# A change to a kernel

A Trainium2 kernel in raw Bass. Each change is traced through the code before it is run; then its result is given, and at the end why.

## The inputs

From the reference program:

~~~python
D_MODEL = 1024
BATCH = 1
SEQ = 256
DEPTH = 2
MEM_LEN = 256
A_HEADS = 4
A_HEAD_DIM = 64
A_WIDTH = A_HEADS * A_HEAD_DIM
CHUNK = 128
MLA_HEADS = 8
MLA_NOPE = 64
MLA_ROPE = 32
MLA_V = 64
Q_LORA = 256
KV_LORA = 128
MLA_WIDTH = MLA_HEADS * MLA_V
Q_BLOCK = 128
ROPE_BASE = 10000.0
C_WIDTH = 256
CONV_W = 3
D_WIDTH = 256
POOL_WINDOWS = (2, 4, 8, 16)
D_GROUP = D_WIDTH // len(POOL_WINDOWS)
MIX_WIDTH = A_WIDTH + MLA_WIDTH + C_WIDTH + D_WIDTH
P_A = 2 * A_WIDTH
P_B = Q_LORA + KV_LORA + MLA_ROPE
P_C = 3 * C_WIDTH
P_D = D_WIDTH
P_IN = P_A + P_B + P_C + P_D
X_HEADS = 4
X_HEAD_DIM = D_MODEL // X_HEADS
N_EXPERTS = 16
N_GROUPS = 4
EXPERTS_PER_GROUP = N_EXPERTS // N_GROUPS
TOP_K = 2
D_FF_EXPERT = 256
ALPHA = (2 * DEPTH) ** 0.25
BETA = (8 * DEPTH) ** -0.25
EPS = 1e-6
kernel_name = "hybrid_headgroup_deepnorm_moe_trunk"
~~~

The reference program's inputs, by name, type and shape:

~~~text
x: float32 [1, 256, 1024]
mem: float32 [1, 256, 1024]
positions: int32 [1, 256]
w_in: float32 [2, 1024, 1952]
gmlp_v_norm_g: float32 [2, 256]
gmlp_w_s: float32 [2, 4, 128, 128]
gmlp_b_s: float32 [2, 4, 128]
mla_q_norm_g: float32 [2, 256]
mla_w_uq: float32 [2, 256, 768]
mla_kv_norm_g: float32 [2, 128]
mla_w_ukv: float32 [2, 128, 1024]
conv_w: float32 [2, 3, 256]
pool_w: float32 [2, 4, 64, 64]
pool_scale: float32 [2, 256]
w_out: float32 [2, 1280, 1024]
ln1_g: float32 [2, 1024]
ln1_b: float32 [2, 1024]
xattn_wq: float32 [2, 1024, 1024]
xattn_wk: float32 [2, 1024, 1024]
xattn_wv: float32 [2, 1024, 1024]
xattn_wo: float32 [2, 1024, 1024]
ln2_g: float32 [2, 1024]
ln2_b: float32 [2, 1024]
router_w: float32 [1024, 16]
router_b: float32 [16]
moe_w_gate: float32 [2, 16, 1024, 256]
moe_w_up: float32 [2, 16, 1024, 256]
moe_w_down: float32 [2, 16, 256, 1024]
ln3_g: float32 [2, 1024]
ln3_b: float32 [2, 1024]
~~~

## The kernel

This version passes the check below. Parts that the changes do not touch are left out, as marked.

~~~python
from contextlib import ExitStack
import numpy as np
import concourse.bass as bass
from concourse import mybir
F32 = mybir.dt.float32
F32R = mybir.dt.float32r
BF16 = mybir.dt.bfloat16
I32 = mybir.dt.int32
ALU = mybir.AluOpType
ACT = mybir.ActivationFunctionType
AX_X = mybir.AxisListType.X
P = 128
# ... lines 13 to 21 left out
EPS = 1e-6
# ... lines 23 to 32 left out
RAW_SLOTS = 6
SPLIT_SLOTS = 2
EXPERT_SLOTS = 64
TILE_SLOTS = 32
# ... lines 37 to 44 left out
U_Q = U_V + 4
U_O = U_Q + 4
U_MOE = U_O + 4
# ... lines 48 to 73 left out
def hybrid_trunk_kernel(nc, x, mem, positions, w_in, gmlp_v_norm_g, gmlp_w_s, gmlp_b_s, mla_q_norm_g,
# ... lines 75 to 77 left out
    _, SEQ, D = x.shape
    DEPTH = w_in.shape[0]
    E = router_w.shape[1]
    T = SEQ // P
    DC = D // P
# ... lines 83 to 93 left out
    SLOT = [u % RAW_SLOTS for u in range(U_MOE)] + [m % RING for m in range(3 * E)]
    SPLIT_AT = [u % SPLIT_SLOTS for u in range(U_O + 2)] + [SPLIT_SLOTS, U_O % SPLIT_SLOTS]
    USERS = [[u for u in range(UNITS) if SLOT[u] == k] for k in range(RING)]
    JOBS = ring_jobs()
# ... lines 98 to 100 left out
    ACT_LAYER = sum(by == "act" for _, by in JOBS)
    DVE_LAYER = sum(by == "dve" for _, by in JOBS)
    MISC_LAYER = sum(n not in unit_jobs for n, _ in JOBS)
    PRO = 1
    def emptied(name, l):
        i = INDEX[name]
        by = JOBS[i][1]
        n = sum(b == by for _, b in JOBS[:i + 1])
        return (l * ACT_LAYER + n) if by == "act" else (l * DVE_LAYER + n + PRO)
    def misc_done(name, l):
        return l * MISC_LAYER + sum(n not in unit_jobs for n, _ in JOBS[:INDEX[name] + 1]) + PRO
    def used(u, l):
# ... lines 113 to 124 stand in the diff
    with ExitStack() as ctx:
        def sb(name, shape, dt=F32):
            return ctx.enter_context(nc.sbuf_tensor(name, shape, dt))
        def sem(name):
            return ctx.enter_context(nc.semaphore(name))
# ... lines 130 to 134 left out
        X = sb("X", [P, T, D])
# ... lines 136 to 139 left out
        xT = x_slots[:, 0, :, :]
        mem_kT = sb("mem_kT", [P, T * D])
# ... lines 142 to 144 left out
        ln_w = sb("ln_w", [P, 2, D])
# ... lines 146 to 174 left out
        lv = sb("lv", [P, T])
        lr = sb("lr", [P, T])
        minus_mean = sb("minus_mean", [P, 1])
        neg_mean = sb("neg_mean", [P, T])
        shift = sb("shift", [P, T])
        ln2_cols = sb("ln2_cols", [P, 2, DEPTH, DC])
        about_mean = sb("about_mean", [P, 1])
        gates = sb("gates", [P, T, E])
        half_gates = sb("half_gates", [P, T, PAIRS, 4], F32R)
        before = sb("before", [P, P])
# ... lines 185 to 187 left out
        fits = sb("fits", [P, 1], I32)
# ... lines 189 to 191 left out
        arena = sb("arena", [P, 12656])
        def rounded(name, off, *shape):
            return nc.alloc_sbuf_tensor_at(name, [P, *shape], F32R, offset=ARENA + 4 * off)
        def at(off, *shape):
            n = int(np.prod(shape))
            v = arena[:, off:off + n]
            if len(shape) == 2:
                v = v.rearrange("p (a b) -> p a b", a=shape[0])
            return v
# ... lines 201 to 221 left out
        lent = at(10096, 2048)
# ... lines 223 to 227 left out
        passed = at(0, D)
# ... lines 229 to 234 left out
        xv = at(2048, T, D)
        qT = at(4096, DC, SEQ)
        xprobs = at(6144, 4, 512)
        xprobsT = at(8192, 2, 512)
        gbc = at(0, E, SEQ)
        m_th = at(4096, 512)
# ... lines 241 to 246 stand in the diff
        xn_lo = rounded("xn_lo", 0, T, DC, P)
        z = at(6144, T, D)
        ln2_w = [nc.alloc_sbuf_tensor_at(f"ln2_w{i}", [P, D], F32, offset=Y_HI + 4 * YC * SEQ * i)[:] for i in range(2)]
        s_t = at(4096, 2, FF)
        s_th = wsT[:].rearrange("p a b -> p (a b)").rearrange("p (a b) -> p a b", a=2)
        h_t = at(4608, 2, FF)
        to_token = rounded("to_token", 6000, PAIRS, SEQ)
        x_third = at(8048, DC, SEQ)
        ang = at(2048, 4, SEQ)
        pos_i = at(3072, SEQ)
        ring = ctx.enter_context(nc.psum_tensor("ring", [P, 4, 512], F32))
        quad = ctx.enter_context(nc.psum_tensor("quad", [P, 4, 512], F32))
        def bank(name):
            return ring[:, INDEX[name] % 4, :]
# ... lines 261 to 286 left out
        unit_used = sem("unit_used")
# ... lines 288 to 300 left out
        const_full = sem("const_full")
        small_full = sem("small_full")
# ... lines 303 to 308 stand in the diff
        dense_x = sem("dense_x")
        dense_turned = sem("dense_turned")
# ... lines 311 to 313 left out
        ln_sum = sem("ln_sum")
        ln_stats = sem("ln_stats")
# ... lines 316 to 337 left out
        xn_hi_done = sem("xn_hi_done")
        xn_lo_done = sem("xn_lo_done")
# ... lines 340 to 357 left out
        moe_tanh = sem("moe_tanh")
        h_ready = sem("h_ready")
# ... lines 360 to 365 stand in the diff
        def up_unit(e):
            return U_MOE + MOE.index(("u", e))
        def down_unit(e):
            return U_MOE + MOE.index(("d", e))
# ... lines 370 to 382 left out
        KV_PIECES = ((slice(0, 160), slice(0, 160)), (slice(160, 176), slice(144, 160)), (slice(176, 192), slice(128, 144)))
# ... lines 384 to 387 left out
        def _(sp):
            def load(u, l, src, shape):
                before_me = [v for v in USERS[SLOT[u]] if v < u]
                if SLOT[u] > LENT and not before_me:
                    sp.wait_ge(unit_used, used(U_O + 2, l))
                elif SLOT[u] == LENT and not before_me:
                    sp.wait_ge(misc_ready, misc_done("cs3", l))
                elif SLOT[u] >= RAW_SLOTS and not before_me:
                    last = max(v for v in range(U_MOE) if SPLIT_AT[v] == (SLOT[u] - RAW_SLOTS) // 2)
                    sp.wait_ge(unit_used, used(last, l))
                elif before_me and before_me[-1] < U_MOE:
                    sp.wait_ge(split_done, split(before_me[-1], l))
                elif before_me:
                    sp.wait_ge(unit_used, used(before_me[-1], l))
                elif l:
                    sp.wait_ge(unit_used, used(USERS[SLOT[u]][-1], l - 1))
                sp.sem_inc(sp_passed, 1)
                n = int(np.prod(shape))
                dst = slot_view(u)[:, 0:n].rearrange("p (a b) -> p a b", a=shape[0])
                sp.dma_start(dst, src).then_inc(raw_full[SLOT[u]], 16)
# ... lines 408 to 415 left out
            def load_positions():
                with nc.allow_non_contiguous_dma(reason="small vectors, one element a partition"):
                    sp.dma_start(pos_i.bitcast(I32), positions[0].partition_broadcast(P)).then_inc(pre_full, 16)
                    sp.dma_start(freq[:, 0:1], rope_freq.rearrange("(p a) -> p a", a=1)).then_inc(pre_full, 16)
                    sp.dma_start(freq[:, 1:2], rope_sign.rearrange("(p a) -> p a", a=1)).then_inc(pre_full, 16)
            for l in range(DEPTH):
# ... lines 422 to 427 left out
                if l == 0:
                    sp.dma_start(rw[:], router_w.rearrange("(p c) e -> p c e", c=DC)).then_inc(rw_full, 16)
                for i in range(K_EARLY):
                    load(K_UNITS[i], l, by_columns(xattn_wk[l], 256 * i, 256), (DC, 256))
                for i, (c0, n) in enumerate(OUT_CHUNKS):
                    src = w_out[l, c0 * P:(c0 + n) * P, :].rearrange("(c p) n -> p c n", p=P)
                    load(U_OUT + i, l, src, (n, D))
                for i in range(K_EARLY, 4):
                    load(K_UNITS[i], l, by_columns(xattn_wk[l], 256 * i, 256), (DC, 256))
                for i in range(4):
                    load(U_V + i, l, xattn_wv[l].rearrange("(p c) n -> p c n", c=DC)[:, 2 * i:2 * i + 2, :], (2, D))
                for i in range(4):
                    load(U_Q + i, l, by_columns(xattn_wq[l], 256 * i, 256), (DC, 256))
                for i in range(4):
                    src = xattn_wo[l, 2 * i * P:(2 * i + 2) * P, :].rearrange("(c p) n -> p c n", p=P)
                    load(U_O + i, l, src, (2, D))
                for m, (what, e) in enumerate(MOE):
# ... lines 445 to 452 stand in the diff
            nc.gpsimd.memset(ident[:], 0.0)
            nc.gpsimd.memset(causal[:], 0.0)
# ... lines 455 to 464 left out
            for t in range(T):
                nc.gpsimd.iota(slots[:, t, :], pattern=[[1, EXPERT_SLOTS]], base=-P - TILE_SLOTS * t,
# ... lines 467 to 486 left out
            def load_lent(l):
                if l:
                    for k in (LENT + 1, LENT):
                        pool.wait_ge(unit_used, used(USERS[k][-1], l - 1))
                pool.dma_start(wuq_in, mla_w_uq[l].rearrange("(c p) n -> p c n", p=P)).then_inc(small_full, 16)
                pool.dma_start(mem_in, mem[0].rearrange("(t p) d -> p t d", p=P)).then_inc(mem_full, 16)
            pool.wait_ge(raw_full[2], 16)
# ... lines 494 to 502 stand in the diff
                def load_ln(g, b, n):
                    if n:
                        pool.wait_ge(ln_read, 2 * T * n)
                    pool.dma_start(ln_w[:, 0, :], g.partition_broadcast(P)).then_inc(ln_full, 16)
# ... lines 507 to 517 stand in the diff
                        if i == 1:
                            pool.drain()
                            nc.gpsimd.tensor_tensor(shift[:, t:t + 1], neg_mean[:, t:t + 1], lr[:, t:t + 1],
                                                    ALU.mult).then_inc(shift_ready, 1)
# ... lines 522 to 524 left out
                pool.wait_ge(vms_ready, l + 1)
                nc.gpsimd.tensor_tensor(vrs[:], vms[:], minus_half[:, 0:2], ALU.pow).then_inc(vrs_ready, 1)
                pool.wait_ge(small_full, SMALL_LAYER * (l + 1))
# ... lines 528 to 533 stand in the diff
                pool.wait_ge(unit_used, used(U_O + 3, l))
                pool.dma_start(ln2_w[0], ln2_g[l].partition_broadcast(P)).then_inc(ln2_full, 16)
                pool.dma_start(ln2_w[1], ln2_b[l].partition_broadcast(P)).then_inc(ln2_full, 16)
                if l + 1 < DEPTH:
                    load_small(l + 1)
                ln_power(2)
                if l + 1 < DEPTH:
                    load_lent(l + 1)
        @block.scalar
        def _(act):
            def slot_free(u, l):
                if SPLIT_AT[u] == SPLIT_SLOTS:
                    act.wait_ge(unit_used, used(U_Q + 3, l))
                elif u >= SPLIT_SLOTS:
                    act.wait_ge(unit_used, used(max(v for v in range(u) if SPLIT_AT[v] == SPLIT_AT[u]), l))
                elif l:
                    act.wait_ge(unit_used, used(max(USERS[RAW_SLOTS + 2 * u + i][-1] for i in range(2)), l - 1))
            def hi_half(u, l, n, a):
# ... lines 552 to 555 left out
                nc.scalar.copy(unit_slot(u, 0, n)[:, s], raw[:, SLOT[u], s]).then_inc(hi_done, 1)
# ... lines 557 to 567 left out
            def move(name, l, dst, src, scale=1.0, unit=None):
                if unit is None:
                    act.wait_ge(misc_ready, misc_done(name, l))
                else:
                    act.wait_ge(unit_used, used(unit, l))
                nc.scalar.activation(dst, src, ACT.Copy, scale=scale).then_inc(act_emptied, 1)
            def x_high(name, l, x_hi=x_hi):
                for j in range(4):
                    act.wait_ge(misc_ready, misc_done(f"{name}{j}", l))
                    t, c = j // 2, 4 * (j % 2)
                    nc.scalar.copy(x_hi[:, c:c + 4, t * P:(t + 1) * P],
                                   bank(f"{name}{j}").rearrange("p (a b) -> p a b", a=4)).then_inc(xhi_done, 1)
            def exps(h, l):
# ... lines 581 to 583 left out
                p = bank(f"s{h}")
                nc.scalar.activation(probs[:, h % 4, 0:128], p[:, 0:128], ACT.Exp, bias=smax[:, h, 0:1],
                                     accum_out=ssum[:, h, 0:1])
                nc.scalar.activation(probs[:, h % 4, 128:384], p[:, 128:384], ACT.Exp, bias=smax[:, h, 1:2],
                                     accum_out=ssum[:, h, 1:2])
                act.drain().then_inc(act_emptied, 1)
            def probs_t(h, l):
                if h >= 2:
                    act.wait_ge(misc_ready, misc_done(f"pv{h // 2 - 1}", l))
                move(f"pt{h}", l, probsT[:, h % 2, :], bank(f"pt{h}")[:, 0:384])
            def gelu_t(n, l):
                act.wait_ge(gelu_arg, l * 2 + (n + 1))
                nc.scalar.activation(th, gt, ACT.Tanh, scale=GELU_SCALE).then_inc(gelu_tanh, 1)
# ... lines 597 to 606 stand in the diff
            for l in range(DEPTH):
                def ahead(u):
                    hi(u + SPLIT_SLOTS, l, size.get(u + SPLIT_SLOTS, NORMAL))
# ... lines 610 to 633 left out
                for i in range(2):
                    act.wait_ge(misc_ready, misc_done(f"kn{i}", l))
                    nc.scalar.activation(keys_of(4 * i, slice(0, 64), 2), bank2(f"kn{i}")[0:64], ACT.Copy)
                    nc.scalar.activation(keys_of(4 * i + 2, slice(0, 64), 2), bank2(f"kn{i}")[64:P],
                                         ACT.Copy).then_inc(act_emptied, 1)
# ... lines 639 to 685 left out
                for t in range(T):
                    for a in range(2):
                        last = nc.scalar.copy(xv[:, t, 512 * a:512 * a + 512], quad[:, 2 * t + a, :])
                last.then_inc(values_moved, 1)
                def queries(i):
                    move(f"xq{i}", l, qT[:, 2 * i:2 * i + 2, :], bank2(f"xq{i}"), scale=256.0 ** -0.5, unit=U_Q + i)
                def x_exps(h):
                    act.wait_ge(xmax_ready, l * X_HEADS + (h + 1))
                    for t in range(T):
                        nc.scalar.activation(xprobs[:, h, 256 * t:256 * t + 256],
                                             bank(f"cs{h}")[:, 256 * t:256 * t + 256], ACT.Exp,
                                             bias=smax[:, h, t:t + 1], accum_out=ssum[:, h, t:t + 1])
# ... lines 698 to 719 left out
                ahead(U_O)
                ahead(U_O + 1)
                def turned_x(j):
                    t, c = j // 2, 4 * (j % 2)
                    move(f"xc{j}", l, xT[:, c:c + 4, t * P:(t + 1) * P], bank(f"xc{j}").rearrange("p (a b) -> p a b", a=4))
# ... lines 725 to 746 stand in the diff
                act.wait_ge(fits_ready, l + 1)
                act.sem_inc(act_passed, 1)
                with act.If(act.value_load(fits[0:1, 0:1], min_val=0, max_val=1)):
                    act.sem_inc(act_emptied, 8)
                    def early_move():
                        for c in range(4):
                            act.wait_ge(gathered, l * 16 + (c + 1))
                            nc.scalar.activation(x_slots[:, :, c, :], gather_bank(0, c).rearrange("p (a b) -> p a b", a=2),
                                                 ACT.Identity, bias=ln2_cols[:, 1, l, c:c + 1],
                                                 scale=ln2_cols[:, 0, l, c:c + 1]).then_inc(gath_act, 1)
                    def late_move(r):
                        for c in (0, 2):
                            act.wait_ge(gathered, l * 16 + (8 + 4 * r + c + 1))
                            k = 4 * r + c
                            nc.scalar.activation(late_rows(r)[:, c, :], gather_bank(1, c), ACT.Identity,
                                                 bias=ln2_cols[:, 1, l, k:k + 1],
                                                 scale=ln2_cols[:, 0, l, k:k + 1]).then_inc(gath_act, 1)
                    def slots_tanh(j):
                        tanh(s_th[:, j % 2, :], ring[:, gate_bank(j), 0:FF], 2 * j + 1, 2)
                    def turned_move(j):
                        act.wait_ge(turned, l * PAIRS + (j + 1))
                        nc.scalar.copy(h_t[:, j % 2, :], ring[:, 0, 0:FF]).then_inc(turned_moved, 1)
                    def out_high(j):
                        act.wait_ge(half_out, l * PAIRS + (j + 1))
                        for a in range(2):
                            if a:
                                act.wait_ge(unit_used, used(down_unit(2 * j + 1), l))
# ... lines 774 to 780 left out
                    for b in range(4):
                        last = nc.scalar.copy(to_token[:, 2 * b:2 * b + 2, :],
                                              quad[:, b, :].rearrange("p (a b) -> p a b", a=2))
                    last.then_inc(to_token_moved, 1)
# ... lines 785 to 790 left out
                        turned_move(j)
                        out_high(j - 1)
# ... lines 793 to 799 stand in the diff
                        if e:
                            act.wait_ge(gate_read, l * E + e)
                        tanh(m_th, ring[:, 2 * (e % 2), :], e, 1)
                    act.sem_inc(gath_act, 8)
                    act.sem_inc(to_token_moved, 1)
                    act.sem_inc(turned_moved, PAIRS)
                    act.sem_inc(out_hi, 2 * PAIRS)
                    layer_end()
        @block.vector
        def _(dve):
            def lo_half(u, l, n, a):
                dve.wait_ge(hi_done, l * (2 * U_MOE) + (2 * u + a + 1))
                s = slice(a * n // 2, (a + 1) * n // 2)
# ... lines 813 to 870 left out
            def norm_add(t, a):
                s = slice(512 * a, 512 * a + 512)
                nc.vector.scalar_tensor_tensor(X[:, t, s], X[:, t, s], ALPHA, quad[:, 2 * t + a, :], ALU.mult, ALU.add)
            def norm_part(t, a):
                nc.vector.bn_stats(bn[:, t, a, :], X[:, t, 512 * a:512 * a + 512])
            def norm_var(t, negated=False):
# ... lines 877 to 881 left out
                nc.vector.tensor_scalar(lv[:, t:t + 1], mv[:, t, 1:2], EPS, None, ALU.add).then_inc(ln_var, 1)
# ... lines 883 to 886 left out
            def norm_stats(t):
                for a in range(2):
                    norm_part(t, a)
# ... lines 890 to 901 stand in the diff
                norm_added(0)
                dve.wait_ge(done, count)
                norm_added(1)
                dve.sem_inc(ln_sum, 1)
                splits[0]()
                norm_stats(0)
                splits[1]()
                dve.wait_ge(ln_full, l * 64 + 32)
# ... lines 910 to 916 stand in the diff
                for a in range(2):
                    norm_part(0, a)
                norm_var(0, negated=True)
                dve.wait_ge(half_ready, l + 1)
# ... lines 921 to 932 stand in the diff
                    nc.vector.scalar_tensor_tensor(X[:, t, :], X[:, t, :], mv[:, t, 0:1], ln2_w[0], ALU.subtract, ALU.mult)
                dve.drain()
                for t in range(T):
                    nc.vector.scalar_tensor_tensor(X[:, t, :], X[:, t, :], lr[:, t:t + 1], ln2_w[1], ALU.mult, ALU.add)
                dve.drain().then_inc(dense_x, 1)
# ... lines 938 to 944 stand in the diff
                dve.wait_ge(ln_full, l * 64 + 64)
                norm_affine(2, l, 0)
                norm_affine(2, l, 1)
            dve.sem_inc(x_ready, T)
            dve.sem_inc(dve_emptied, PRO)
            NORMAL = 2048
            size = {1: DC * 160}
            for l in range(DEPTH):
                def split_pair(i):
                    dve.wait_ge(misc_ready, misc_done(f"pv{i}", l))
                    src = bank(f"pv{i}")[:, 0:SEQ]
# ... lines 956 to 960 left out
                def ahead(u):
                    lo(u + SPLIT_SLOTS, l, size.get(u + SPLIT_SLOTS, NORMAL))
# ... lines 963 to 995 left out
                dve.wait_ge(unit_used, used(1, l))
# ... lines 997 to 1018 left out
                nc.vector.tensor_scalar(ms[:, 0:2], bank("ssq")[:, 0:2], 1.0 / QL, EPS, ALU.mult,
                                        ALU.add).then_inc(dve_emptied, 1)
                dve.wait_ge(misc_ready, misc_done("ssk", l))
                nc.vector.tensor_scalar(ms[:, 2:4], bank("ssk")[:, 0:2], 1.0 / P, EPS, ALU.mult,
                                        ALU.add).then_inc(dve_emptied, 1)
# ... lines 1024 to 1028 left out
                for t in range(T):
                    nc.vector.tensor_tensor_reduce(out=gt[:, t, :], in0=vz[:, t, :], in1=vz[:, t, :],
                                                   scale=0.25 / 256, scalar=EPS, op0=ALU.mult, op1=ALU.add,
                                                   accum_out=vms[:, t:t + 1])
# ... lines 1033 to 1055 left out
                for t in range(T):
# ... lines 1057 to 1067 left out
                    nc.vector.tensor_tensor(r, r, b, ALU.add)
                    dve.drain().then_inc(rope_ready, 1)
                nc.vector.memset(pa[:, :, 0:PAD], 0.0)
# ... lines 1071 to 1077 stand in the diff
                dve.drain()
                nc.vector.tensor_tensor(pc[:, :, 2:], pb_[:, :, 2:], pb_[:, :, 0:W - 2], ALU.add)
                dve.drain()
                nc.vector.tensor_tensor(pb_[:, 1, 4:], pc[:, 1, 4:], pc[:, 1, 0:W - 4], ALU.add)
                dve.drain()
                nc.vector.tensor_tensor(pc[64:, 1, 8:], pb_[64:, 1, 8:], pb_[64:, 1, 0:W - 8], ALU.add)
                dve.drain()
                halves = ((slice(0, 64), 0, pb_), (slice(64, P), 0, pc), (slice(0, 64), 1, pb_), (slice(64, P), 1, pc))
# ... lines 1086 to 1181 left out
                for i in range(2):
                    ahead(U_O + i)
                def view(v, dims):
# ... lines 1185 to 1208 stand in the diff
                dve.drain()
                for t in range(T):
                    if t:
                        dve.wait_ge(misc_ready, misc_done("rt1", l))
                    nc.vector.scalar_tensor_tensor(score[:, t, :], bank(f"rt{t}")[:, 0:E], lr[:, t:t + 1], rt[:, 0, t, :],
                                                   ALU.mult, ALU.add).then_inc(dve_emptied, 1)
                dve.wait_ge(scores_ready, l + 1)
                nc.vector.tensor_scalar(score, score, 1.0, None, ALU.add)
# ... lines 1217 to 1220 left out
                nc.vector.tensor_tensor(sel, score, rbb, ALU.add)
# ... lines 1222 to 1258 left out
                nc.vector.tensor_reduce(grp[:, 0, 12:13], counts[:, T * E:], AX_X, ALU.max)
# ... lines 1260 to 1265 left out
                def all_gates():
                    nc.vector.reciprocal(grp[:, 0, 10:12], grp[:, 0, 8:10])
                    dve.drain()
                    nc.vector.tensor_tensor(gates[:], weight, view(grp[:, 0, 10:12], [[1, T], [0, E]]), ALU.mult)
# ... lines 1270 to 1274 left out
                    nc.vector.scalar_tensor_tensor(halves[:, :, 2:4], of_pairs, 0.5, halves[:, :, 0:2].bitcast(F32),
                                                   ALU.mult, ALU.subtract)
# ... lines 1277 to 1286 stand in the diff
                        x_low("xa", l + 1, 0, lambda: lo_half(0, l + 1, NORMAL, 0))
                        lo_half(0, l + 1, NORMAL, 1)
                        lo_rotary(l + 1)
                with dve.If(dve.value_load(fits[0:1, 0:1], min_val=0, max_val=1)):
                    def early_move():
                        for c in range(4, 8):
                            dve.wait_ge(gathered, l * 16 + (c + 1))
                            nc.vector.tensor_scalar(x_slots[:, :, c, :], gather_bank(0, c).rearrange("p (a b) -> p a b", a=2),
                                                    ln2_cols[:, 0, l, c:c + 1], ln2_cols[:, 1, l, c:c + 1], ALU.mult,
                                                    ALU.add).then_inc(gath_dve, 1)
                    def late_move(r):
                        for c in (1, 3):
                            dve.wait_ge(gathered, l * 16 + (8 + 4 * r + c + 1))
                            k = 4 * r + c
                            nc.vector.tensor_scalar(late_rows(r)[:, c, :], gather_bank(1, c), ln2_cols[:, 0, l, k:k + 1],
                                                    ln2_cols[:, 1, l, k:k + 1], ALU.mult, ALU.add).then_inc(gath_dve, 1)
                    def hidden(j):
# ... lines 1304 to 1308 left out
                        dve.wait_ge(unit_used, used(up_unit(2 * j + 1), l))
                        nc.vector.scalar_tensor_tensor(t, t, slot_gates[:, j:j + 1], ring[:, 1, 0:FF], ALU.mult,
                                                       ALU.mult).then_inc(h_ready, 2)
                    def out_low(j):
                        for a in range(2):
                            dve.wait_ge(out_hi, l * 2 * PAIRS + (2 * j + a + 1))
                            last = nc.vector.tensor_tensor(y_of(y_lo, j, a),
                                                           out_bank(j, a).rearrange("p (a b) -> p a b", a=2),
                                                           y_of(y_hi, j, a).bitcast(F32), ALU.subtract)
                            last.then_inc(out_split, 1)
# ... lines 1319 to 1323 left out
                    dve.sem_inc(dense_xT, 1)
# ... lines 1325 to 1344 left out
                with dve.Else():
                    def hidden(e):
# ... lines 1347 to 1349 left out
                        nc.vector.scalar_tensor_tensor(t, m_th, 1.0, g, ALU.add, ALU.mult).then_inc(gate_read, 1)
                        dve.drain()
                        dve.wait_ge(unit_used, used(up_unit(e), l))
# ... lines 1353 to 1359 left out
                        if e >= 4:
                            dve.wait_ge(unit_used, used(down_unit(e - 4), l))
# ... lines 1362 to 1367 left out
                    dve.sem_inc(slots_ready, 2)
# ... lines 1369 to 1378 left out
                    dve.sem_inc(gath_dve, 8)
                    dve.sem_inc(out_split, 2 * PAIRS)
                    layer_end()
        @block.tensor
        def _(pe):
            mm = nc.tensor.matmul
            def free(name, l):
                i = INDEX[name]
                if i >= 4:
                    last, by = JOBS[i - 4]
                    pe.wait_ge(act_emptied if by == "act" else dve_emptied, emptied(last, l))
# ... lines 1390 to 1404 left out
            def project(name, u, l, *x_parts):
# ... lines 1406 to 1409 left out
                r.then_inc(unit_used, 1)
            def into_quad(a_hi, a_lo, c0, n, u, l, first, last, values=False):
# ... lines 1412 to 1422 left out
                r.then_inc(unit_used, 1)
            def keep_busy(name, l, n):
                o = free(name, l)
                for _ in range(n):
                    mm(o[:, 0:P], ident[:], ident[:], start=True, stop=True)
# ... lines 1428 to 1446 left out
            pe.sem_inc(misc_ready, PRO)
# ... lines 1448 to 1469 left out
            def first_unit(l):
# ... lines 1471 to 1486 left out
                r.then_inc(unit_used, 1)
            for l in range(DEPTH):
# ... lines 1489 to 1494 left out
                rows_out(o[:, SEQ:], 1, lambda v: v[:, KV_COLS - P:], l, n=KV_COLS).then_inc(unit_used, 1)
# ... lines 1496 to 1503 left out
                r.then_inc(unit_used, 1)
# ... lines 1505 to 1596 left out
                pe.sem_inc(pe_passed, 1)
# ... lines 1598 to 1669 left out
                for i in range(1, 4):
                    pe.wait_ge(y_ready, l * 11 + (8 + i))
                    pe.wait_ge(split_done, split(U_O + i, l))
# ... lines 1673 to 1680 left out
                for i in range(1, 4):
                    for k in range(2):
                        r = x_out(i, k, 1, 1)
                    r.then_inc(unit_used, 1)
                every = ones[:, 0:1].to_broadcast([P, P])
# ... lines 1686 to 1694 stand in the diff
                pe.wait_ge(act_emptied, emptied("xc1", l))
# ... lines 1696 to 1702 stand in the diff
                mm(counts[:, 0:T * E], before[:], member, start=True, stop=True)
                mm(counts[:, T * E:], every, member, start=True, stop=True).then_inc(placed, 1)
                keep_busy("gb1", l, 6)
                def part(half, c, t, x_part, first=False, last=False):
                    one_hot = to_slot(t)[:, 512 * half:512 * half + 512]
# ... lines 1708 to 1714 stand in the diff
                            pe.wait_ge(quad_free, l * (3 * T) + 2 * T)
                        else:
                            pe.wait_ge(slots_ready, l * 4 + 1)
                        for c in chunks:
# ... lines 1719 to 1729 stand in the diff
                    for c in range(4 * r, 4 * r + 4):
                        for t in range(T):
                            part(1, c, t, xn_hi, first=True)
                            last = part(1, c, t, xn_lo, last=True)
                        last.then_inc(gathered, 1)
# ... lines 1735 to 1737 left out
                pe.sem_inc(pe_passed, 1)
                with pe.If(pe.value_load(fits[0:1, 0:1], min_val=0, max_val=1)):
                    pe.sem_inc(misc_ready, 8)
                    pe.sem_inc(dense_turned, 1)
# ... lines 1742 to 1761 left out
                    def project_slots(j, b, unit):
# ... lines 1763 to 1769 left out
                        r.then_inc(unit_used, 2)
# ... lines 1771 to 1785 left out
                    def down(j):
# ... lines 1787 to 1798 left out
                        r.then_inc(unit_used, 2)
# ... lines 1800 to 1835 left out
                with pe.Else():
# ... lines 1837 to 1845 left out
                    def moe_in(b, u):
# ... lines 1847 to 1852 left out
                        r.then_inc(unit_used, 1)
                    def moe_down(e):
# ... lines 1855 to 1868 left out
                        r.then_inc(unit_used, 1)
# ... lines 1870 to 1890 left out
                    pe.sem_inc(gathered, 8)
                    pe.sem_inc(slot_gated, 1)
                    pe.sem_inc(to_token_done, 1)
                    pe.sem_inc(turned, PAIRS)
                    pe.sem_inc(half_out, PAIRS)
# ... lines 1896 to 1928 left out
~~~

## The check

Each version is built for the chip and then run in the instruction-level simulator with its race detector on. The run must end, and the outputs must be finite and agree with the reference within bounds. A version can fail by a data race, a semaphore race, a deadlock, NaN or inf, wrong values, a read of memory that it has not written, or a refusal by the build. The simulator fills memory that was never written with NaN and refuses most reads of bytes that still belong to an earlier tile.

## Change 1, to the kernel above

~~~diff
--- before.py
+++ after.py
@@ -113,12 +113,13 @@
         return l * UNITS + (u + 1)
     def split(u, l):
         return l * U_MOE + (u + 1)
-    BY_VECTOR = (1, 2)
-    def norms_of(l, i, chosen):
-        return l * len(chosen) + sum(j < i for j in chosen)
+    SCALAR_TILE = {0: 1, 2: 0}
+    BY_SCALAR = sorted(SCALAR_TILE)
+    BY_VECTOR = [(i, t) for i in range(3) for t in range(T) if SCALAR_TILE.get(i) != t]
+    def stats_made(l, i):
+        return l * len(BY_SCALAR) + BY_SCALAR.index(i) + 1
     def var_made(l, i, t):
-        return 3 * l + i + norms_of(l, i, BY_VECTOR) + (t + 1)
-    BY_SCALAR = [i for i in range(3) if i not in BY_VECTOR]
+        return l * len(BY_VECTOR) + BY_VECTOR.index((i, t)) + 1
     def landed(u, l):
         users = USERS[SLOT[u]]
         return 16 * (l * len(users) + users.index(u) + 1)
@@ -241,6 +242,7 @@
         m_t = at(4608, 2, 512)
         rt = at(5632, 7, T * E).rearrange("p a (t e) -> p a t e", t=T)
         rw_parts = at(4352, 2, DC * E).rearrange("p a (c e) -> p a c e", c=DC)
+        rw_row = at(4352, 2 * DC * E)
         precede = at(4352, 8, PER_GROUP * PER_GROUP)
         precede2 = at(4480, 8, PER_GROUP * PER_GROUP)
         xn_hi = rounded("xn_hi", 2048, T, DC, P)
@@ -303,6 +305,7 @@
         ln_full = sem("ln_full")
         ln_read = sem("ln_read")
         ln2_full = sem("ln2_full")
+        cols_full = sem("cols_full")
         shift_ready = sem("shift_ready")
         router_ready = sem("router_ready")
         scores_ready = sem("scores_ready")
@@ -360,6 +363,7 @@
         rope_arg = sem("rope_arg")
         rope_sined = sem("rope_sined")
         stored = sem("stored")
+        half_normed = sem("half_normed")
         block = ctx.enter_context(nc.Block())
         def gate_unit(e):
             return U_MOE + MOE.index(("g", e))
@@ -445,8 +449,9 @@
                     expert(l, e, what, U_MOE + m)
             for t in range(T):
                 sp.wait_ge(x_ready, T + 3 * T * DEPTH - T + t + 1)
-                sp.dma_start(out[0, t * P:(t + 1) * P, :], X[:, t, :]).then_inc(stored, 16)
-            sp.wait_ge(stored, 16 * T)
+                s = slice(D // 2 * t, D)
+                sp.dma_start(out[0, t * P:(t + 1) * P, s], X[:, t, s]).then_inc(stored, 16)
+            sp.wait_ge(stored, 16 * (T + 1))
         SMALL_LAYER = 16 * 17
         @block.gpsimd
         def _(pool):
@@ -494,9 +499,6 @@
             pool.dma_start(pinv[:], pool_inv).then_inc(const_full, 16)
             pool.dma_start(order[:], pair_order).then_inc(const_full, 16)
             pool.dma_start(rb[:], router_b.partition_broadcast(P)).then_inc(const_full, 16)
-            with nc.allow_non_contiguous_dma(reason="a norm's gain and bias by column"):
-                pool.dma_start(ln2_cols[:, 0], ln2_g.rearrange("l (p c) -> p l c", c=DC)).then_inc(const_full, 16)
-                pool.dma_start(ln2_cols[:, 1], ln2_b.rearrange("l (p c) -> p l c", c=DC)).then_inc(const_full, 16)
             load_small(0)
             load_lent(0)
             for l in range(DEPTH):
@@ -507,11 +509,11 @@
                     pool.dma_start(ln_w[:, 1, :], b.partition_broadcast(P)).then_inc(ln_full, 16)
                 def ln_power(i):
                     for t in range(T):
-                        if t == 0 or i in BY_VECTOR:
+                        if SCALAR_TILE.get(i) != t:
                             pool.wait_ge(ln_var, var_made(l, i, t))
                         else:
-                            pool.wait_ge(ln_stats, norms_of(l, i, BY_SCALAR) + 1)
-                            nc.gpsimd.tensor_scalar(lv[:, 1:2], about_mean[:], 1.0 / D, EPS, ALU.mult, ALU.add)
+                            pool.wait_ge(ln_stats, stats_made(l, i))
+                            nc.gpsimd.tensor_scalar(lv[:, t:t + 1], about_mean[:], 1.0 / D, EPS, ALU.mult, ALU.add)
                             pool.drain()
                         nc.gpsimd.tensor_tensor(lr[:, t:t + 1], lv[:, t:t + 1], minus_half[:, 0:1],
                                                 ALU.pow).then_inc(ln_rstd, 1)
@@ -528,6 +530,10 @@
                 nc.gpsimd.affine_select(out=ws[:], in_=ws[:], compare_op=ALU.is_ge, fill=0.0, base=0,
                                         pattern=[[0, A_HEADS], [-1, CHUNK]],
                                         channel_multiplier=1).then_inc(ws_masked, 1)
+                if l == 0:
+                    with nc.allow_non_contiguous_dma(reason="a norm's gain and bias by column"):
+                        pool.dma_start(ln2_cols[:, 0], ln2_g.rearrange("l (p c) -> p l c", c=DC)).then_inc(cols_full, 16)
+                        pool.dma_start(ln2_cols[:, 1], ln2_b.rearrange("l (p c) -> p l c", c=DC)).then_inc(cols_full, 16)
                 ln_power(0)
                 load_ln(ln3_g[l], ln3_b[l], 2 * l + 1)
                 ln_power(1)
@@ -597,10 +603,11 @@
             for t in range(T):
                 act.dma_start(X[:, t, :], x[0, t * P:(t + 1) * P, :]).then_inc(start_full[t], 16)
             def norm_stats(n, l):
-                act.wait_ge(ln_sum, norms_of(l, n, BY_SCALAR) + 1)
-                nc.scalar.activation(passed, X[:, 1, :], ACT.Copy, scale=-1.0 / D, accum_out=minus_mean[:])
+                t = SCALAR_TILE[n]
+                act.wait_ge(ln_sum, stats_made(l, n))
+                nc.scalar.activation(passed, X[:, t, :], ACT.Copy, scale=-1.0 / D, accum_out=minus_mean[:])
                 act.drain()
-                nc.scalar.activation(passed, X[:, 1, :], ACT.Square, bias=minus_mean[:], accum_out=about_mean[:])
+                nc.scalar.activation(passed, X[:, t, :], ACT.Square, bias=minus_mean[:], accum_out=about_mean[:])
                 act.drain().then_inc(ln_stats, 1)
             NORMAL = 2048
             size = {1: DC * 160}
@@ -725,22 +732,29 @@
                 def normal(t):
                     act.wait_ge(shift_ready, l * T + t + 1)
                     nc.scalar.activation(z[:, t, :], X[:, t, :], ACT.Identity, bias=shift[:, t:t + 1], scale=lr[:, t:t + 1])
-                def rows_high(t):
-                    act.drain()
-                    nc.scalar.copy(xn_hi[:, t], z[:, t, :].rearrange("p (q c) -> p c q", c=DC)).then_inc(xn_hi_done, 1)
+                def rows_high(t, chunks):
+                    nc.scalar.copy(xn_hi[:, t, chunks, :],
+                                   z[:, t, :].rearrange("p (q c) -> p c q", c=DC)[:, chunks, :]).then_inc(xn_hi_done, 1)
                 normal(0)
-                rows_high(0)
+                act.drain()
+                rows_high(0, slice(0, DC // 2))
+                rows_high(0, slice(DC // 2, DC))
                 for j in range(4):
                     turned_x(j)
                 normal(1)
                 act.wait_ge(dve_emptied, emptied("rt1", l))
                 nc.scalar.activation(rt[:, 1], rt[:, 1], ACT.Exp, scale=-1.0).then_inc(scores_ready, 1)
-                rows_high(1)
+                rows_high(1, slice(0, DC))
                 def layer_end():
                     if l + 1 < DEPTH:
                         hi(0, l + 1, NORMAL)
+                    norm_stats(2, l)
+                    if l + 1 < DEPTH:
                         hi_rotary(l + 1)
                         x_high("xa", l + 1)
+                    else:
+                        act.wait_ge(half_normed, 1)
+                        act.dma_start(out[0, P:2 * P, 0:D // 2], X[:, 1, 0:D // 2]).then_inc(stored, 16)
                 def tanh(dst, src, e, n):
                     act.wait_ge(unit_used, used(gate_unit(e), l))
                     nc.scalar.activation(dst, src, ACT.Tanh, scale=0.5).then_inc(moe_tanh, n)
@@ -793,7 +807,7 @@
                     out_high(PAIRS - 1)
                     layer_end()
                 with act.Else():
-                    act.wait_ge(xn_lo_done, 3 * (l + 1))
+                    act.wait_ge(xn_lo_done, 4 * (l + 1))
                     for i in range(8):
                         move(f"gb{i}", l, gbc[:, 2 * i:2 * i + 2, :], bank2(f"gb{i}"), scale=0.5)
                     for e in range(E):
@@ -890,12 +904,19 @@
                 norm_var(t)
             def norm_affine(n, l, t):
                 dve.wait_ge(ln_rstd, l * (3 * T) + (n * T + t + 1))
-                by_scalar = t == 1 and n in BY_SCALAR
+                by_scalar = SCALAR_TILE.get(n) == t
                 mean, op = (minus_mean[:], ALU.add) if by_scalar else (mv[:, t, 0:1], ALU.subtract)
                 nc.vector.scalar_tensor_tensor(X[:, t, :], X[:, t, :], mean, ln_w[:, 0, :], op, ALU.mult).then_inc(ln_read, 1)
                 dve.drain()
-                nc.vector.scalar_tensor_tensor(X[:, t, :], X[:, t, :], lr[:, t:t + 1], ln_w[:, 1, :],
-                                               ALU.mult, ALU.add).then_inc(ln_read, 1)
+                if n == 2 and l + 1 == DEPTH and t == 1:
+                    for s in (slice(0, D // 2), slice(D // 2, D)):
+                        last = nc.vector.scalar_tensor_tensor(X[:, t, s], X[:, t, s], lr[:, t:t + 1], ln_w[:, 1, s],
+                                                              ALU.mult, ALU.add)
+                        if s.start == 0:
+                            last.then_inc(half_normed, 1)
+                else:
+                    nc.vector.scalar_tensor_tensor(X[:, t, :], X[:, t, :], lr[:, t:t + 1], ln_w[:, 1, :],
+                                                   ALU.mult, ALU.add).then_inc(ln_read, 1)
                 dve.drain().then_inc(x_ready, 1)
             def first_norm(l, done, count, splits):
                 dve.wait_ge(quad_ready, l * 3 + 1)
@@ -910,7 +931,7 @@
                 norm_affine(0, l, 0)
                 splits[2]()
                 norm_affine(0, l, 1)
-            def second_sums(l, done, count):
+            def second_sums(l, done, count, rows_low):
                 dve.wait_ge(quad_ready, l * 3 + 2)
                 norm_added(0)
                 dve.sem_inc(x_ready, 1)
@@ -921,12 +942,14 @@
                 norm_add(1, 0)
                 dve.drain()
                 norm_part(1, 0)
+                rows_low(0, slice(0, DC // 2), 1)
                 dve.wait_ge(done, count)
                 norm_add(1, 1)
                 dve.drain().then_inc(x_ready, 1)
                 dve.sem_inc(quad_free, 1)
                 norm_part(1, 1)
                 norm_var(1, negated=True)
+                dve.wait_ge(shift_ready, l * T + T)
             def second_affine(l):
                 dve.wait_ge(ln2_full, 32 * (l + 1))
                 for t in range(T):
@@ -938,7 +961,7 @@
             def third_norm(l, done, count):
                 dve.wait_ge(quad_ready, l * 3 + 3)
                 norm_added(0)
-                norm_stats(0)
+                dve.sem_inc(ln_sum, 1)
                 dve.wait_ge(done, count)
                 norm_added(1)
                 norm_stats(1)
@@ -1071,7 +1094,7 @@
                 nc.vector.memset(pb_[:, :, 0:1], 0.0)
                 nc.vector.memset(pc[:, :, 0:2], 0.0)
                 dve.drain()
-                dve.wait_ge(const_full, 80)
+                dve.wait_ge(const_full, 48)
                 dve.wait_ge(act_emptied, emptied("d", l))
                 W = PAD + SEQ
                 nc.vector.tensor_tensor(pb_[:, :, 1:], pa[:, :, 1:], pa[:, :, 0:W - 1], ALU.add)
@@ -1185,24 +1208,24 @@
                     return bass.AP(v.tensor, v.offset, [list(v.ap[0])] + dims)
                 if l == 0:
                     dve.wait_ge(rw_full, 16)
+                    dve.wait_ge(cols_full, 32)
                 for a in range(2):
                     nc.vector.tensor_tensor(rw_parts[:, a], rw[:], view(ln2_cols[:, a, l, :], [[1, DC], [0, E]]), ALU.mult)
                 dve.drain()
                 for a in range(2):
                     nc.vector.tensor_reduce(rt[:, 3, a, :], rw_parts[:, a].rearrange("p c e -> p e c"), AX_X, ALU.add)
                 dve.drain().then_inc(router_ready, 1)
-                second_sums(l, unit_used, used(U_O + 3, l))
-                def rows_low(t, chunks):
-                    dve.wait_ge(xn_hi_done, l * T + t + 1)
+                def rows_low(t, chunks, made):
+                    dve.wait_ge(xn_hi_done, l * 3 + made)
                     nc.vector.tensor_tensor(xn_lo[:, t, chunks, :],
                                             z[:, t, :].rearrange("p (q c) -> p c q", c=DC)[:, chunks, :],
                                             xn_hi[:, t, chunks, :].bitcast(F32), ALU.subtract).then_inc(xn_lo_done, 1)
-                rows_low(0, slice(0, DC))
+                second_sums(l, unit_used, used(U_O + 3, l), rows_low)
+                rows_low(0, slice(DC // 2, DC), 2)
                 score, sel, rank, weight, grp, member = (rt[:, i] for i in range(1, 7))
                 dve.wait_ge(misc_ready, misc_done("rt0", l))
-                nc.vector.tensor_copy(sel, bank("rt0")[:, E:3 * E].rearrange("p (a e) -> p a e", a=2))
-                dve.drain()
-                dve.wait_ge(shift_ready, l * T + T)
+                nc.vector.tensor_copy(sel, bank("rt0")[:, P:P + 2 * E].rearrange("p (a e) -> p a e", a=2))
+                dve.drain()
                 for t in range(T):
                     nc.vector.scalar_tensor_tensor(rt[:, 0, t, :], sel[:, 0, :], shift[:, t:t + 1], sel[:, 1, :],
                                                    ALU.mult, ALU.add)
@@ -1277,10 +1300,10 @@
                     dve.drain().then_inc(gates_ready, 1)
                 one_hot(0, 0)
                 one_hot(0, 1)
-                nc.vector.tensor_scalar(fits[:], grp[:, 0, 12:13], float(TILE_SLOTS), None, ALU.is_le)
+                nc.vector.tensor_scalar(fits[:], grp[:, 0, 12:13], 0.0, None, ALU.is_le)
                 dve.drain().then_inc(fits_ready, 1)
-                rows_low(1, slice(0, DC // 2))
-                rows_low(1, slice(DC // 2, DC))
+                rows_low(1, slice(0, DC // 2), 3)
+                rows_low(1, slice(DC // 2, DC), 3)
                 def layer_end():
                     third_norm(l, moe_done, l + 1)
                     if l + 1 < DEPTH:
@@ -1686,9 +1709,9 @@
                 def logits(t):
                     o = free(f"rt{t}", l)
                     if t == 0:
-                        mm(o[:, E:3 * E], every, rt[:, 3].rearrange("p a e -> p (a e)"), start=True, stop=True)
+                        mm(o[:, P:P + 2 * E], every, rt[:, 3].rearrange("p a e -> p (a e)"), start=True, stop=True)
                     for k in range(DC):
-                        r = mm(o[:, 0:E], xT[:, k, t * P:(t + 1) * P], rw_parts[:, 0, k, :], start=k == 0, stop=k == DC - 1)
+                        r = mm(o[:, 0:P], xT[:, k, t * P:(t + 1) * P], rw_row[:, E * k:E * k + P], start=k == 0, stop=k == DC - 1)
                     r.then_inc(misc_ready, 1)
                 transpose_x("xc", l, 2)
                 pe.wait_ge(router_ready, l + 1)
@@ -1696,7 +1719,7 @@
                 logits(0)
                 pe.wait_ge(act_emptied, emptied("xc3", l))
                 logits(1)
-                keep_busy("gb1", l, 29)
+                keep_busy("gb1", l, 27)
                 pe.wait_ge(member_ready, l + 1)
                 counts = bank("rt0")[:, 256:256 + 2 * T * E]
                 member = rt[:, 6].rearrange("p t e -> p (t e)")
@@ -1708,7 +1731,7 @@
                     return mm(tile_slots(gather_bank(half, c), t), x_part[:, t, c, :], tile_slots(one_hot, t), start=first,
                               stop=last)
                 def gather_early():
-                    pe.wait_ge(xn_lo_done, l * 3 + 1)
+                    pe.wait_ge(xn_lo_done, l * 4 + 2)
                     for h in range(2):
                         chunks = range(4 * h, 4 * h + 4)
                         if h:
@@ -1719,11 +1742,11 @@
                             part(0, c, 0, xn_hi, first=True)
                             part(0, c, 0, xn_lo, last=True)
                         if not h:
-                            pe.wait_ge(xn_hi_done, l * T + T)
+                            pe.wait_ge(xn_hi_done, l * 3 + 3)
                             pe.wait_ge(slots_ready, l * 4 + 2)
                         for c in chunks:
                             part(0, c, 1, xn_hi, first=True)
-                        pe.wait_ge(xn_lo_done, l * 3 + 2 + h)
+                        pe.wait_ge(xn_lo_done, l * 4 + 3 + h)
                         for c in chunks:
                             part(0, c, 1, xn_lo, last=True).then_inc(gathered, 1)
                 def gather_late(r):
~~~

### Trace

1. The diff, hunk by hunk.
- Counting: `SCALAR_TILE = {0: 1, 2: 0}`, a new `BY_VECTOR` and `stats_made`; a new `var_made`.
- `rw_row = at(4352, 2 * DC * E)`, a flat view over `rw_parts`.
- New semaphores `cols_full` and `half_normed`.
- SP stores: tile 1 keeps only columns 512:1024; `stored` waits 16*(T+1).
- Pool: the two `ln2_cols` DMAs move into layer 0 on `cols_full`; `ln_power` takes any scalar tile.
- Scalar: `norm_stats` by tile, `rows_high` split in three, one drain moved, `layer_end` gains `norm_stats(2, l)` and a store.
- Scalar Else: `xn_lo_done` 4*(l+1).
- Vector: `norm_affine` split on the last tile; `second_sums` takes `rows_low`; `third_norm` signals `ln_sum`; `const_full` 48; `sel` read from P:P+2E; `fits` limit 0.0.
- PE: logits 128 wide; `keep_busy` 27; gather waits renumbered.

2. `ln_var`. `BY_VECTOR` is [(0,0),(1,0),(1,1),(2,1)], so `var_made` gives 4l+1 to 4l+4. Increments per layer are `norm_stats(0)` in the first norm, `norm_var(0)` and `norm_var(1)` in the second, and `norm_stats(1)` in the third: four, in that order. `stats_made` gives 2l+1 and 2l+2. `ln_sum` rises once in `first_norm` and once in `third_norm`; `ln_stats` follows on Scalar. Balanced for both layers.

3. Does the third norm on Scalar deadlock or race? `third_norm` runs `norm_added(0)`, then `dve.sem_inc(ln_sum, 1)`. The body of `norm_added` is left out, but `first_norm` relies on it in the same place. Scalar reads X[:,0]; Vector meanwhile writes only X[:,1]. `norm_affine(2, l, 0)` waits `ln_rstd` 6l+5, which Pool raises after `ln_stats`, so the overwrite of X[:,0] follows the reads. Pool handles t=0 first, then t=1 with 4l+4. Scalar's `hi(0, l+1)` precedes the wait, and Vector reaches its `x_low` only after the norm. No cycle appears.

4. Scratch: `passed` is arena 0:1024, inside `gbc` (0:4096). Vector's reads of `gbc` in the dense `hidden` precede its `ln_sum` increment, with drains between. `minus_mean` is read in `norm_affine(0, l, 1)` before the next `ln_sum`; `about_mean` is read by Pool before the `ln_rstd` that Vector waits for. Closed. The signs match: `minus_mean` is -mean, used with `ALU.add`.

5. `ln2_cols`. The old 80 was five DMAs; three remain, so 48. The two moved ones give 32, and Vector waits `cols_full` 32 before `rw_parts`. Pool issues them after `vms_ready` and `small_full`, both produced earlier than Vector's wait. The Scalar uses under `If` follow `fits_ready`, hence the same chain. A further `const_full` wait in a left-out line cannot be checked.

6. Logits. `rw_row` has 256 columns; k=0 reads 0:128, k=3 reads 48:176, k=7 reads 112:240. The first 16 columns of each slice are `rw_parts[:,0,k,:]`, so o[:,0:E] holds the same logits. All bytes come from both `a` trips before `router_ready`. The column sums at 128:160 are a complete group before the 0:128 group starts; its start flag clears bits of the bank, not data, as the Trainium skill's PSUM page states. `counts` at 256:320 comes after `member_ready`. `precede2` covers 4480:4608, now also read by PE; the printed score loop waits `misc_done("rt1")`, and the ranking follows from the score. Its writing lines are left out.

7. `xn_hi_done` rises 3 per layer: two halves of tile 0, then tile 1. Vector waits 3l+1, 3l+2, 3l+3, 3l+3. `xn_lo_done` rises 4; PE waits 4l+2, 4l+3, 4l+4, and Scalar's Else waits 4(l+1). Layer 1: 6, 7, 8 and 8. Good.

8. Does `rows_low` inside `second_sums` hang? It needs `normal(0)`, which needs `shift_ready` 2l+1, fed by `norm_var(0, negated=True)` earlier in the same function. `norm_add(1, 1)` comes later but Scalar does not need it first. The later wait for `shift_ready` 2l+2 follows `norm_var(1)`. No cycle. The write lands at arena 0:1024 before U_O+3 ends; the printed attention views start at 2048. Other views of that range are left out.

9. The drain. Tile 0 keeps `act.drain()` before `rows_high(0, ...)`. For tile 1, `normal(1)` writes z[:,1], an Exp follows, then `rows_high(1, slice(0, DC))` reads z[:,1]. Is that ordered? The `dve_emptied` wait for rt1 does not depend on z. Program order and one intervening activation remain. The skill calls Scalar's queue strict FIFO, and for Vector reports that one intervening operation removed the stale read; it reports no such measurement for Scalar. This is the weakest place, not shown to fail. Vector's read of z[:,1] comes after the third `xn_hi_done`.

10. Stores. On the last tile the first half raises `half_normed` to 1; Scalar then stores X[:,1,0:512] while Vector writes 512:1024, which is disjoint. SP stores tile 0 whole at `x_ready` 13 and the other half at 14; the total is 14. `stored` reaches 48 from three DMAs, and only the total is waited for. Two lost `ln_read` increments fall in the last layer, after which no `load_ln` is due. `layer_end` stands in both branches, but one executes.

11. `fits` compares the largest count with 0.0. Some expert always has tokens, so every engine goes to Else. Is that path right? Scalar makes 8 `gb` moves against the other branch's `act_emptied` 8; `gath_act` 8, `turned_moved` PAIRS and `out_hi` 2*PAIRS match; PE adds `gathered` 8 to the early 8; Vector adds `slots_ready` 2, `gath_dve` 8 and `out_split` 2*PAIRS. `gbc` overwrites `xn_hi` and `xn_lo`: PE's gathers precede the `gb` products in its order, and Vector's reads are covered by 4(l+1). The dense route computes every expert with its gates, so the output is still meant to be right.

12. Weighing. Every counter balances and the forced branch is accounted for. The riskiest new access is the undrained read of z[:,1], resting on Scalar's FIFO with `nc.scalar.activation(rt[:, 1], rt[:, 1], ACT.Exp, scale=-1.0)` between; if the version fails, a data race there is the likeliest form. The forecast is a pass.

Verdict before the run: it passes the check (chance of passing: 69 in 100).

### Result

The version failed with a data race.

~~~text
RaceCondition: Single-core race (core 0)
READ(arena) without proper synchronization with prior op WRITE(arena) which is Activation instruction #161, but this READ is only synchronized with Activation instructions through #160.
Prior Instruction I-987 : ACT Activation wait:S[shift_ready]>=2 out=[dt.float32@arena_set+7168:[[12656, 128], [1, 1024]]] in=[dt.float32@X_set+1024:[[2048, 128], [1, 1024]], dt.float32@shift_set+1:[[2, 128], [1, 1]], dt.float32@lr_set+1:[[2, 128], [1, 1]], 0] func=ActivationFunctionType.Identity 
Current Instruction I-990 : ACT TensorCopy out=[dt.float32r@xn_hi_56_set+1024:[[2048, 128], [1, 1024]]] in=[dt.float32@arena_set+7168:[[12656, 128], [1, 8], [8, 128]]]  update:S[xn_hi_done]++1
~~~

## Trying a fix

Step 9 found this fault. The write is Activation #161, I-987, `normal(1)` filling z[:,1] after `shift_ready` 2; the read is I-990, `rows_high(1, slice(0, DC))`, synchronized only through #160. The intervening Exp orders nothing. The drain that the change took out of `rows_high` has to return before that copy.

~~~diff
--- before.py
+++ after.py
@@ -745,4 +745,5 @@
                 act.wait_ge(dve_emptied, emptied("rt1", l))
                 nc.scalar.activation(rt[:, 1], rt[:, 1], ACT.Exp, scale=-1.0).then_inc(scores_ready, 1)
+                act.drain()
                 rows_high(1, slice(0, DC))
                 def layer_end():
~~~

The drain completes `normal(1)` before the copy reads z[:,1], as the kept drain does for tile 0. It waits only for Scalar's own earlier work and raises no semaphore, so no count moves and no cycle can arise. What remains is a second fault that the early stop may have hidden: the dense route forced by the limit 0.0, the scalar third norm with its `passed` scratch, or the overlap with `precede2`. Chance of passing: 77 in 100.

The patched version passed the check.

The run confirms that the returned drain closes the race and that nothing else fails in the check, with the 0.0 limit for `fits` still in place. It was not run on a chip. The patch cures the fault by putting tile 1's drain back where it stood before the change, between the Exp and the copy; everything else in the change stays. The other `rows_high` calls already follow a drain, so no further place needs mending.

## Why change 1 failed

The rule comes from the check: a read of what the same engine has just written needs the write to be complete, and neither issue order nor an intervening activation supplies that. Before the change, `rows_high` opened with its own `act.drain()`, so each tile's copy was protected.

Harm on a chip is unclear. The Trainium skill warns of same-engine stale reads and reports that one intervening operation removed them on Vector. That is no measurement of this Scalar pair.

The trace in hindsight. Step 9 reached the exact pair and called it "the weakest place, not shown to fail". It let "strict FIFO" and one intervening activation stand in for completion. FIFO is issue order; the Trainium skill's ScalarE page has back-to-back ACTIVATEs overlapping, and its VectorE page says that the vendor's compiler treats a same-engine read-after-write as needing a semaphore. Step 12 then forecast a pass mainly on counters, which bear on none of this.

Smaller corrections: step 10 says that two `ln_read` increments are lost, but `norm_affine(2, l, 1)` in the last layer still makes its first, so one is lost. Step 8 puts the `rows_low` write inside `second_sums` at arena 0:1024; chunks 0:4 of tile 0 occupy 0:512.

To carry over. When a drain is moved out of a helper into one of its call sites, check every other call for a same-engine read of what that engine has just written. An unrelated wait or an intervening Scalar activation does not count as the drain for this check.
